# A change to a kernel

A Trainium2 kernel in Tile. Each change is traced through the code before it is run; then its result is given, and at the end why.

## The inputs

From the reference program:

~~~python
D_MODEL = 1024
BATCH = 1
SEQ = 512
DEPTH = 2
CTX_LEN = 256
GRID_W = 64
N_MIXERS = 4
MLP_HIDDEN = 4 * D_MODEL
N_MOD = 6
NORM_EPS = 1e-6
NEG_INF = -1e30
ATTN_HEADS = 16
ATTN_KV_HEADS = 4
ATTN_GROUP = ATTN_HEADS // ATTN_KV_HEADS
HEAD_DIM = D_MODEL // ATTN_HEADS
WINDOW = 128
ATTN_BLOCK = 128
ROPE_BASE = 10000.0
ROPE_AXIS_DIM = HEAD_DIM // 2
ROPE_FREQS = ROPE_AXIS_DIM // 2
GLA_HEADS = 4
GLA_KEY_DIM = D_MODEL // 2
GLA_VAL_DIM = D_MODEL
GLA_DK = GLA_KEY_DIM // GLA_HEADS
GLA_DV = GLA_VAL_DIM // GLA_HEADS
GLA_GATE_RANK = 16
GLA_TAU = 16.0
SCAN_CHUNK = 64
RWKV_HEAD_SIZE = 64
RWKV_HEADS = D_MODEL // RWKV_HEAD_SIZE
RWKV_DECAY_RANK = 64
RWKV_AAA_RANK = 64
RWKV_GATE_RANK = 128
RWKV_LN_EPS = 64e-5
L2_EPS = 1e-12
HGRN_EXPAND = 128
HGRN_HEADS = D_MODEL // HGRN_EXPAND
HGRN_FORGET_DIM = HGRN_HEADS * HGRN_EXPAND
HGRN_IN_DIM = D_MODEL // HGRN_HEADS
N_ATTN_LAYERS = (DEPTH + 3) // N_MIXERS
N_GLA_LAYERS = (DEPTH + 2) // N_MIXERS
DEPTH_2 = 1
CHUNK = 64
def setup_inputs(seed=0):
    out = dict(first_inputs(seed))
    for name, value in second_inputs(seed + 1).items():
        if name != "x":
            out[name + "_2"] = value
    return out
def setup_inputs(seed=0):
    import zlib
    import numpy as np
    out = dict(_drawn_inputs(seed))
    spreads = {}
    factors = {'g_post_mix': 3.098,
     'g_pre_mlp': 3.933,
     'g_post_mlp': 3.417,
     'attn_sink': 8.0,
     'gla_g_norm': 5.267,
     'mix_norm_gain_2': 5.508,
     'b_gate_2': 8.0,
     'q_gain_2': 8.0,
     'k_gain_2': 8.0,
     'rel_bias_2': 7.785,
     'ssm_lambda_re_2': 188.592,
     'ssm_lambda_im_2': 10.226,
     'ssm_log_step_2': 3.302,
     'ssm_b_re_2': 23.326,
     'ssm_b_im_2': 21.641,
     'ssm_c_re_2': 23.464,
     'ssm_c_im_2': 23.508,
     'b_glu_2': 36.629,
     'group_bias_2': 64.0,
     'expert_bias_2': 64.0,
     'ffn_norm_gain_2': 8.0}
    for name, (base, spread) in spreads.items():
        noise = np.random.default_rng([zlib.crc32(name.encode()), seed]).standard_normal(out[name].shape)
        drawn = base * np.exp(spread * noise) if base else spread * noise
        out[name] = jnp.asarray(drawn.astype(out[name].dtype))
    for name, factor in factors.items():
        out[name] = (out[name] * factor).astype(out[name].dtype)
    return out
~~~

## The kernel

This version passes the check below. Parts that the changes do not touch are left out, as marked.

~~~python
import math
from contextlib import ExitStack
import numpy as np
import concourse.bass as bass
import concourse.tile as tile
from concourse import mybir
from concourse.masks import make_identity
F32 = mybir.dt.float32
F32R = mybir.dt.float32r
BF = mybir.dt.bfloat16
I32 = mybir.dt.int32
U32 = mybir.dt.uint32
# ... lines 13 to 16 left out
P = 128
D = 1024
KC = 8
# ... lines 20 to 23 left out
def _unit_in(w, c=256):
    k, n = w.shape
    return np.ascontiguousarray(
        w.reshape(k // P, P, n // c, c).transpose(2, 1, 0, 3).reshape(n // c, P, -1))
def _unit_out(w):
    k, n = w.shape
    return np.ascontiguousarray(
        w.reshape(k // 256, 2, P, n).transpose(0, 2, 1, 3).reshape(k // 256, P, -1))
def _cols(v):
    return np.ascontiguousarray(v.reshape(-1, P).T)
def _rope_tables():
    inv = (10000.0 ** (-np.arange(16, dtype=np.float32) * 2.0 / 32)).astype(np.float32)
    pos = np.arange(L)
    ang = np.stack([(pos // 64).astype(np.float32)[:, None] * inv,
                    (pos % 64).astype(np.float32)[:, None] * inv], axis=1)
    cos, sin = np.cos(ang).astype(np.float32), np.sin(ang).astype(np.float32)
    t = np.zeros((2, P, L), np.float32)
# ... lines 41 to 46 left out
class Small:
    def __init__(self):
        self.parts, self.at, self.n = [], {}, 0
    def add(self, name, a):
        a = np.ascontiguousarray(a, np.float32).reshape(P, -1)
# ... lines 52 to 54 left out
    def array(self):
        return np.concatenate(self.parts, axis=1)
def prep(i):
    o = {}
    g = lambda n: np.asarray(i[n], np.float32)
    s = Small()
    o["x"] = g("x")[0].reshape(4, P, D)
    o["ctx"] = g("ctx")[0].reshape(2, P, D)
    cc = np.zeros((P, KC, 2), np.float32)
    cc[:, :, 0] = g("c")[0].reshape(KC, P).T
# ... lines 65 to 76 stand in the diff
        for half in range(2):
            h = (2 * (t // 4) + half) * 4 + t % 4
            perm += list(range(h * 64, h * 64 + 64))
    o["w_o0"] = _unit_out(g("attn_w_o")[0][perm])
    o["w_in2"] = _unit_in(g("w_in_2")[0])
    o["w_glu"] = _unit_in(g("w_glu_2")[0], 512)
    wb = g("w_branch_2")[0]
    o["w_br"] = np.concatenate([_unit_in(wb[:512], 512), _unit_in(wb[512:], 512)])
    o["w_out2"] = _unit_out(g("w_out_2")[0])
    rows = np.arange(P)[:, None] - (np.arange(512)[None, :] - 384)
    o["rel"] = np.ascontiguousarray(g("rel_bias_2")[0][:, np.clip(rows, -63, 256) + 63])
    gp = lambda a: np.ascontiguousarray(
        a.reshape((16, 2, 64) + a.shape[2:]).transpose((1, 2, 0) + tuple(range(3, a.ndim + 1))).reshape((P, 16) + a.shape[2:]))
    o["ssm_b"] = np.stack([gp(g("ssm_b_re_2")[0]), gp(g("ssm_b_im_2")[0])], axis=1)
    o["ssm_c"] = np.stack([gp(g("ssm_c_re_2")[0].transpose(0, 2, 1)), gp(g("ssm_c_im_2")[0].transpose(0, 2, 1))], axis=1)
    s.add("ssm_lre", gp(g("ssm_lambda_re_2")[0]))
    s.add("ssm_lim", gp(g("ssm_lambda_im_2")[0]))
    s.add("ssm_ls", gp(np.broadcast_to(g("ssm_log_step_2")[0][:, None], (32, 64))))
# ... lines 95 to 98 left out
    s.add("q_gain", np.broadcast_to(g("q_gain_2")[0], (P, 64)))
    s.add("k_gain", np.broadcast_to(g("k_gain_2")[0], (P, 64)))
    wgu = np.concatenate([g("w_e_gate_2")[0], g("w_e_up_2")[0]], axis=2)
    wgu = wgu.reshape(16, 2, 4, P, 512).transpose(0, 1, 3, 2, 4).reshape(16, 2, P, 2048)
    wd = g("w_e_down_2")[0].reshape(16, 1, 2, P, D).transpose(0, 1, 3, 2, 4).reshape(16, 1, P, 2048)
    o["w_e"] = np.concatenate([wgu, wd], axis=1)
    wr = np.concatenate([g("w_group_router_2")[0], g("w_expert_router_2")[0]], axis=1)
    o["w_router"] = np.ascontiguousarray(wr.reshape(KC, P, 20).transpose(1, 0, 2))
    s.add("r_bias", np.broadcast_to(np.concatenate([g("group_bias_2")[0], g("expert_bias_2")[0]]), (P, 20)))
    o["ffn_gain"] = g("ffn_norm_gain_2")[0]
    s.add("ffn_gain", _cols(g("ffn_norm_gain_2")[0]))
    o["gla_in"] = _unit_in(g("gla_w_in")[0])
    o["w_o1"] = _unit_out(g("gla_w_o")[0])
    o["gla_down"] = np.ascontiguousarray(
        g("gla_w_gate_down")[0].reshape(2, KC, P, 16).transpose(2, 1, 0, 3)).reshape(P, KC, 32)
    o["gla_down"] = np.ascontiguousarray(np.concatenate([o["gla_down"]] * 3, axis=2))
    up = np.zeros((P, 2, 512), np.float32)
# ... lines 116 to 121 left out
    s.add("sink", np.broadcast_to(g("attn_sink")[0], (P, 16)))
# ... lines 123 to 125 left out
class Kern:
    def __init__(self, tc, A, at):
        self.tc, self.nc, self.A, self.at = tc, tc.nc, A, at
        self.stack = ExitStack()
        e = self.stack.enter_context
# ... lines 131 to 142 left out
        self.identb = self.c.tile([P, P], BF, name="identb")
# ... lines 144 to 146 left out
        self.sides = {"left": "left", "right": "right"}
        self.mhalf = self.c.tile([P, 4], F32, name="mhalf")
        nc.vector.memset(self.mhalf, -0.5)
    def right(self, name, bufs=1):
        return self.tc.tile_pool(name=name, bufs=bufs, side=self.sides["right"])
    def left(self, name, bufs=1):
        return self.tc.tile_pool(name=name, bufs=bufs, side=self.sides["left"])
    def opened(self, pool):
        st = ExitStack()
        return st.enter_context(pool), st
    def scratch(self, side="right"):
        st = ExitStack()
        self.s = st.enter_context(self.tc.tile_pool(name="scratch", bufs=1, side=side))
        return st
    def residual(self, ctx):
        lat = self.stack.enter_context(self.left("xl"))
        return [(lat if i < 4 else ctx).tile([P, D], F32, name=self.nm("x")) for i in range(6)]
    def sm(self, name):
        a, n = self.at[name]
        return self.small[:, a:a + n]
    def nm(self, s):
        self.n += 1
        return f"{s}_{self.n}"
    def raw(self, ap, tag="raw"):
        r = self.w.tile([P, 2048], F32, tag=tag, name=self.nm("raw"))
        self.loaded = self.nc.sync.dma_start(r, ap).ins
        return r
    def unit(self, ap, r=None, to=None, after=None, pool=False):
        r = self.raw(ap) if r is None else r
        hi, lo = to or (self.w.tile([P, 2048], F32R, tag="w" + x, name=self.nm("w" + x)) for x in ("hi", "lo"))
# ... lines 177 to 201 left out
    def rsqrt(self, ss, n, dim):
# ... lines 203 to 210 left out
        for _ in range(3):
# ... lines 212 to 215 left out
    def sumsq(self, x, n=D):
        ss = self.tiny(1)
        junk = self.s.tile([P, D], BF, tag="junk", name=self.nm("junk"))
        self.nc.scalar.activation(junk[:, :n], x, AF.Square, accum_out=ss)
        return ss
    def prenorm(self, x, scale, shift, h, col, wide=True, dv=0, pool=False):
        nc = self.nc
        hi, lo = h
        r = self.rsqrt(self.sumsq(x), 1, D)
        xn = self.s.tile([P, D], F32, tag="xn", name=self.nm("xn"))
        scaled = nc.vector.tensor_scalar(xn, x, r, None, op0=ALU.mult).ins
        f = self.s.tile([P, KC, P], F32, tag="h", name=self.nm("h"))
        if wide:
            b = self.bank2().rearrange("p (k t) -> p k t", k=KC)
            bs = [b[:, k, :] for k in range(KC)]
        else:
            bs = [b[:, k * P:k * P + P] for b in (self.bank(), self.bank()) for k in range(4)]
        for k, b in enumerate(bs):
            nc.tensor.transpose(b, xn[:, k * P:(k + 1) * P], self.ident)
        for k, b in enumerate(bs):
            if k < dv:
# ... lines 237 to 248 left out
    def postnorm(self, x, y, gate, pool=True):
        nc = self.nc
        ss2 = self.tiny(2)
        w = D // len(y)
        for n, b in enumerate(y):
            junk = self.s.tile([P, D], BF, tag="junk", name=self.nm("junk"))
            nc.scalar.activation(junk[:, :w], b, AF.Square, accum_out=ss2[:, n:n + 1])
# ... lines 256 to 259 left out
        r = self.rsqrt(ss, 1, D)
        if len(y) == 1:
            if not pool:
                nc.vector.scalar_tensor_tensor(y[0], y[0], r, gate, op0=ALU.mult, op1=ALU.mult)
                nc.vector.tensor_add(x, x, y[0])
                return
            nc.gpsimd.tensor_mul(y[0], y[0], gate)
            nc.vector.scalar_tensor_tensor(x, y[0], r, x, op0=ALU.mult, op1=ALU.add)
            return
        for n, b in enumerate(y):
            d = slice(n * w, n * w + w)
            t = self.s.tile([P, D], F32, tag="pn", name=self.nm("pn"))[:, d]
            nc.vector.scalar_tensor_tensor(t, b, r, gate[:, d], op0=ALU.mult, op1=ALU.mult)
            nc.vector.tensor_add(x[:, d], x[:, d], t)
    def mod_init(self):
        nc = self.nc
        self.csil = self.c.tile([P, KC, 32], F32, name="csil")
# ... lines 277 to 282 stand in the diff
        b = self.bank()
        for u in range(2):
            w = self.A[f"w_mod{l}"][4 * m + 2 * half + u]
            if own:
                r = own.tile([P, 2048], F32, tag="mraw", name=self.nm("raw"), bufs=4)
                nc.sync.dma_start(r, w)
            else:
                r = self.raw(w, raws[u])
            for kk in range(2):
                for st in range(4):
                    kc = 4 * kk + st
                    nc.tensor.matmul(b[32 * st:32 * st + 32, u * 256:u * 256 + 256], self.csil[:, kc, :],
                                     r[:, kc * 256:kc * 256 + 256], start=kk == 0, stop=kk == 1,
                                     skip_group_check=True)
        rows = pool.tile([P, 4, P], F32, tag=tag, name=self.nm("rows"), bufs=1)
        nc.scalar.copy(rows, b.rearrange("p (k t) -> p k t", k=4))
        b = self.bank()
        for k in range(4):
            nc.tensor.transpose(b[:, k * P:k * P + P], rows[:, k], self.ident)
        c0 = 8 * m + 4 * half
        v = b.rearrange("p (k s r) -> p k r s", k=4, s=4)[:, :, 0:2, :]
        nc.vector.tensor_reduce(self.modT[l][:, c0:c0 + 4, :], v, axis=AX.X, op=ALU.add)
# ... lines 305 to 310 stand in the diff
        if (l, which) not in self.aff:
            self.aff[l, which] = [self.c.tile([P, 2, KC], F32, name=self.nm("aff")) for _ in range(2)]
        sc, sh = self.aff[l, which]
        gp = self.sm(f"g_pre_{which}{l}")
        at = lambda m: slice(8 * m + ks.start, 8 * m + ks.stop)
        for b in range(2):
            nc.vector.scalar_tensor_tensor(sc[:, b, ks], self.modT[l][:, at(m0 + 1), b], 1.0, gp[:, ks],
                                           op0=ALU.add, op1=ALU.mult)
            nc.vector.tensor_copy(sh[:, b, ks], self.modT[l][:, at(m0), b])
        return sc, sh
    def mod_gate(self, l, which, b, pool):
        nc = self.nc
        m = 2 if which == "mix" else 5
        v = self.tiny(KC)
        nc.vector.tensor_mul(v, self.modT[l][:, 8 * m:8 * m + 8, b], self.sm(f"g_post_{which}{l}"))
        out = pool.tile([P, D], F32, tag=f"gate{b}", name=self.nm("gate"))
        ps = self.bank2()
        for k in range(KC):
            nc.tensor.matmul(ps[:, k * P:k * P + P], v[:, k:k + 1].to_broadcast([P, P]), self.ident,
# ... lines 330 to 332 left out
    def inproj(self, hs, unit, m, outs, kcs=KC):
        wh, wl = unit
        n = wh.shape[1] // kcs
        for kc in range(kcs):
            c = slice(kc * n + m * P, kc * n + m * P + P)
            self.mm3s(outs, wh[:, c], wl[:, c], [h[0][:, kc, :] for h in hs], [h[1][:, kc, :] for h in hs],
# ... lines 339 to 359 left out
def first_norm(K, h):
    nc, A = K.nc, K.A
    hi, lo = h
    K.mod_init()
    with K.left("start") as sp, K.scratch():
        xT = sp.tile([P, KC, NCTX + L], F32, name="xT")
        xs = []
        for i in range(6):
            xs.append(sp.tile([P, D], F32, tag="xi", name=K.nm("x"), bufs=6))
            nc.sync.dma_start(xs[i], A["ctx"][i] if i < 2 else A["x"][i - 2])
        def turned(i, x):
            r = K.rsqrt(K.sumsq(x), 1, D)
            nc.vector.tensor_scalar(x, x, r, None, op0=ALU.mult)
            b = K.bank2().rearrange("p (k t) -> p k t", k=KC)
            for kc in range(KC):
                nc.tensor.transpose(b[:, kc, :], x[:, kc * P:(kc + 1) * P], K.ident)
            nc.scalar.copy(xT[:, :, i * P:i * P + P], b)
# ... lines 377 to 385 left out
        for half in range(2):
            for m in (1, 0):
                K.mod_half(sp, 0, m, half, own=sp)
            raw = K.raw(A["w_qkv"][4 + half])
            sc, sh = K.mod_affine(0, "mix", slice(4 * half, 4 * half + 4))
            for i in range(0 if half else 6):
                turned(i, xs[i])
            for kc in range(4 * half, 4 * half + 4):
                affine(kc)
                if kc % 4 == 0:
                    units.append(K.unit(None, raw))
    return units
def layer0_attn(K):
    tc, nc, A = K.tc, K.nc, K.A
    st = ExitStack()
    rp = st.enter_context(K.right("rope"))
    rope = rp.tile([P, 2, L], F32, name="rope")
    hp = st.enter_context(K.right("h0"))
    h0 = K.pair(hp, "h0", [P, KC, NCTX + L])
# ... lines 405 to 408 left out
    with ExitStack() as left:
        qp = left.enter_context(tc.tile_pool(name="qkv", bufs=1))
        Q = [qp.tile([P, NCTX + L], F32R, name=K.nm("Q")) for _ in range(16)]
        KH = [qp.tile([P, NCTX + L], F32R, name=K.nm("KH")) for _ in range(4)]
        KL = [qp.tile([P, NCTX + L], F32R, name=K.nm("KL")) for _ in range(4)]
        V = qp.tile([P, 6, 256], F32, name="v")
        mask = qp.tile([P, 2, P], BF, name="mask")
# ... lines 416 to 420 left out
        sk = qp.tile([P, 3, 16], BF, name="sk")
        sr = qp.tile([P, 16], F32, name="sr")
        sink3 = qp.tile([3, 16], BF, name="sink3")
        one3 = qp.tile([3, P], BF, name="one3")
        nc.vector.memset(one3, 1.0)
        nc.vector.tensor_copy(sk[:, 0], K.sm("sink"))
        nc.vector.tensor_sub(sr, K.sm("sink"), sk[:, 0])
# ... lines 428 to 432 left out
        with st:
            swap = [(i + 16) % 32 for i in range(32)]
            def qk_chunk(u, m, isq):
# ... lines 436 to 441 left out
                nc.vector.stream_shuffle(t, b[:, 512:], swap)
# ... lines 443 to 464 left out
                    for a, s, o in ((0, lo_, hi_), (1, hi_, lo_)):
                        q = Q[4 * c + 2 * m + a]
                        nc.scalar.copy(q[s], r[s])
                        nc.vector.tensor_sub(q[o], r[s], q[s].bitcast(F32))
        K.ctx_pool, K.ctx_close = K.opened(K.right("xc"))
        K.opool = ExitStack()
# ... lines 471 to 478 stand in the diff
                bl = qb - 2
                w0, w1 = (max(bl - 1, 0), min(bl + 1, 3)) if lat else (0, -1)
                nl = (w1 - w0 + 1) * P
                a0 = 512 - nl
                n = nl + NCTX + 1
                qs = slice(qb * P, qb * P + P)
                nmx, den = K.tiny(4), K.tiny(4)
                pr = []
                if lat and j % 2 == 0:
                    three = K.w.tile([P, 2048], F32, tag="wlo", name=K.nm("p3"))[:, :1926]
                    three = three.rearrange("p (g n) -> p g n", g=3)
                for g in range(4):
# ... lines 491 to 514 left out
                    nc.gpsimd.tensor_mul(p[:, :n - 1], p[:, :n - 1], den[:, g:g + 1].to_broadcast([P, n - 1]))
                    pr.append(p)
                    yield
                done.append((qb, j, pr, den, [2 + w for w in range(w0, w1 + 1)] + [0, 1]))
            def values(*two):
                qb, j, _, _, tiles = two[0]
                nt = len(tiles)
                O = K.bank()
                for c, kt in enumerate(tiles):
                    if c % 2 == 0:
                        n_t[0] += n_t[0] > 0
                        if n_t[0] % 3:
                            w = K.w.tile([P, 2048], F32, tag="whi", name=K.nm("pt"))
# ... lines 528 to 530 left out
                    for i, (_, _, pr, _, _) in enumerate(two):
                        T = K.bank()
                        for g in range(4):
                            nc.tensor.transpose(T[:, g * P:g * P + P], pr[g][:, c * P:c * P + P], K.ident)
                        x = (c % 2 * 2 + i) * 512
                        ts.append(w[:, x:x + 512])
                        if i:
                            nc.vector.tensor_copy(ts[i], T)
                        else:
                            nc.scalar.copy(ts[i], T)
# ... lines 541 to 544 left out
                    if c < nt - 1:
                        yield
# ... lines 547 to 554 left out
            for x in range(12):
                qb, jj = ctx.pop(0) if x % 3 == 2 else lat.pop(0)
                for i in range(2):
                    for n, _ in enumerate(scores(qb, 2 * jj + i)):
                        if n != 1:
                            next(last, None)
                        if n == 1 and (x > 8 or i == 0) and mods:
                            K.mod_half(ap, *mods.pop(0))
                for _ in last:
                    pass
                last = values(*done[-2:])
            n_t[0] = 0
            for _ in last:
# ... lines 568 to 574 stand in the diff
    with K.tc.tile_pool(name="wres", bufs=1, side=K.sides[side]) as wp:
        def split(i, o, t):
            oh = wp.tile([P, KC, P], F32R, tag="oh", name=K.nm("oh"), bufs=2)
            ol = wp.tile([P, KC, P], F32R, tag="ol", name=K.nm("ol"), bufs=2)
            for kcs, x in o if isinstance(o, list) else [(slice(0, KC), o)]:
                nc.scalar.copy(oh[:, kcs], x[:, :, t * P:t * P + P])
                nc.vector.tensor_sub(ol[:, kcs], x[:, :, t * P:t * P + P], oh[:, kcs].bitcast(F32))
            return oh, ol
        us = [pre[u] if pre else K.unit(w_units[u]) for u in range(2)]
        now = split(*tiles[0])
        for u in range(2, 4):
            r = K.raw(w_units[u])
            hi, lo = (wp.tile([P, 2048], F32R, name=K.nm("wr")) for _ in range(2))
# ... lines 588 to 594 left out
        for x, (i, _, _) in enumerate(tiles):
            oh, ol = now
            bs = [K.bank(), K.bank()]
            if halves and x == len(tiles) - 1:
                for n, b in enumerate(bs):
# ... lines 600 to 602 left out
                finish(*last)
                last = i, bs
                break
            for kc in range(KC):
                wh, wl = us[kc // 2]
                n = [slice(0, 512), slice(512, 1024)]
                K.mm3s(bs, oh[:, kc, :], ol[:, kc, :], [wh[:, kc % 2, x] for x in n],
                       [wl[:, kc % 2, x] for x in n], kc == 0, kc == KC - 1)
                if kc == 0 and x + 1 < len(tiles):
                    now = split(*tiles[x + 1])
                if last and kc == cut:
# ... lines 614 to 620 stand in the diff
    where = [(g, t) for g, n in enumerate(nts) for t in range(n)]
    with tc.tile_pool(name="mlp", bufs=1, side=side) as mp, tc.tile_pool(name="mlph", bufs=4, side=side) as hp:
        acc = [mp.tile([P, D], F32, name=K.nm("acc")) for _ in range(ntile)]
        hid = {}
        def squares(pairs, parts):
            for g, c, n, out in parts:
                hh, hl = (x[:, c:c + n] for x in pairs[g])
                f = hp.tile([P, nts[g] * P], F32, tag=f"hf{g}", name=K.nm("hf"), bufs=1)[:, :n]
# ... lines 629 to 632 left out
        hpair = lambda: [K.pair(hp, f"hid{g}", [P, n * P]) for g, n in enumerate(nts)]
        product = lambda u, m, parts: K.inproj([[x[:, :, c:c + n] for x in hs[g]] for g, c, n, _ in parts], u, m,
                                               [p[3] for p in parts])
        def front():
            cut = [(0, 0, 256), (0, 256, 256)] if split else [(g, 0, n * P) for g, n in enumerate(nts)]
            us = [K.unit(A[f"w_mlp_in{l}"][b]) for b in range(2)]
            todo = []
            for b in range(2):
                hid[b] = []
                for m in range(2):
                    if b == 0:
                        outs = [K.bank()[:, :n] for _, _, n in cut]
                    else:
                        ps = K.bank2()
                        outs = [ps[:, i * 512:i * 512 + n] for i, (_, _, n) in enumerate(cut)]
# ... lines 648 to 655 left out
        def first(b):
            u = K.unit(A[f"w_mlp_in{l}"][b])
            hid[b] = []
            for m in range(2):
                ps = K.bank2()
                parts = [(g, 0, n * P, ps[:, g * 512:g * 512 + n * P]) for g, n in enumerate(nts)]
# ... lines 662 to 664 left out
        def second(blocks):
            us = [K.unit(A[f"w_mlp_out{l}"][b]) for b in blocks]
            if blocks[-1] == NB - 1:
                swap()
            ks = [(b, m) for b in blocks for m in range(2)]
            for i, (g, t) in enumerate(where):
                d = slice(t * P, t * P + P)
                bs = [K.bank(), K.bank()]
                for x, (b, m) in enumerate(ks):
                    hh, hl = hid[b][m][g]
                    wh, wl = us[b - blocks[0]]
                    n = [slice(m * D, m * D + 512), slice(m * D + 512, m * D + D)]
                    K.mm3s(bs, hh[:, d], hl[:, d], [wh[:, x] for x in n], [wl[:, x] for x in n],
                           x == 0, x == len(ks) - 1)
                for n in range(2):
                    a = acc[i][:, n * 512:n * 512 + 512]
                    if blocks[0] == 0:
                        nc.scalar.copy(a, bs[n])
                    else:
                        nc.vector.tensor_add(a, a, bs[n])
                if blocks[-1] == NB - 1 and i:
                    finish(i - 1, [acc[i - 1]])
            if blocks[-1] == NB - 1:
                finish(i, [acc[i]])
        front()
        for b in range(1, NB):
            if b > 1:
# ... lines 692 to 702 stand in the diff
    A = K.A
# ... lines 704 to 710 stand in the diff
    pre = lambda i, sc, sh, wide=True, dv=0, pool=False: K.prenorm(X[i], sc[:, i // 4], sh[:, i // 4], h[i // 4], i % 4 * P, wide, dv, pool)
    with K.scratch(), K.right("gate") as gp:
        gates = []
        def finish(i, bs):
            if not gates:
                gates.extend(K.mod_gate(0, "mix", b, gp) for b in range(2))
            K.postnorm(X[i], bs, gates[i // 4])
            if i < 4:
                pre(i, sc, sh, dv=0, pool=i < 3)
# ... lines 720 to 722 left out
        out_full(K, A["w_o0"], [(i, ol, i) for i in range(4)] + [(4 + i, oc, i) for i in range(2)], finish,
                 pre=w_o, loaded=loads)
    K.opool.close()
    h[1] = K.pair(h_close.enter_context(K.left("h1c")), "hc", [P, KC, NCTX])
    with K.scratch(), K.right("gate") as gp:
        for i in (4, 5):
# ... lines 729 to 734 stand in the diff
            hcp, K.hc_close = K.opened(K.left("h2c"))
# ... lines 736 to 743 stand in the diff
    tc, nc, A = K.tc, K.nc, K.A
    v, a, mm = nc.vector, nc.scalar, nc.tensor.matmul
    s = 1.0 / 16.0
    K.opool = ExitStack()
    qk = K.opool.enter_context(K.right("glaqk"))
    zq = qk.tile([P, 4, L], F32, name="zq")
    zk = qk.tile([P, 4, NCTX + L], F32, name="zk")
    st = ExitStack()
    zp = st.enter_context(K.right("gla"))
    zv = zp.tile([P, 6, D], F32, name="zv")
    zd = zp.tile([P, NCTX + L], F32R, name="zd")
    wu = zp.tile([P, 2, 512], F32R, name="wu")
    def v_units(*cs):
        us = [K.unit(A["gla_in"][4 + c]) for c in cs]
        for t in (2, 3, 4, 5, 0, 1):
            bs = [K.bank()[:, :256] for _ in cs]
            K.natproj(hc if t < 2 else hl, t if t < 2 else t - 2, us, bs)
            for c, b in zip(cs, bs):
                a.copy(zv[:, t, c * 256:c * 256 + 256], b)
    with K.right("glaw") as wp:
        v_units(0, 1)
        wf = wp.tile([P, 2, 512], F32, name="wu_f")
        wh = wp.tile([P, 2, 512], F32R, name="wu_h")
        nc.scalar.dma_start(wf, A["gla_up"])
        less = wp.tile([P, 1], F32, name="less")
# ... lines 769 to 777 left out
        wd = [wp.tile([P, KC, 96], t, name=K.nm("wd")) for t in (F32, F32R, F32R)]
# ... lines 779 to 804 left out
    K.hc_close.close()
    pp = st.enter_context(K.right("glap", 2))
    og = pp.tile([P, 4, D], F32, name="og", bufs=1)
    gn = pp.tile([P, 256], F32, name="gla_gn", bufs=1)
    nc.scalar.dma_start(gn, A["gla_gn"][None, :].to_broadcast([P, 256]))
# ... lines 810 to 821 left out
    def decays(h):
        out = []
        for d in range(2):
# ... lines 825 to 849 left out
            v.tensor_sub(y, y, m3[:, 0, :, None].to_broadcast([P, 4, P]))
# ... lines 851 to 863 left out
    def states(h, dec):
# ... lines 865 to 869 left out
        kc_ = hp.tile([P, 4, P], F32, tag="ktc", name=K.nm("ktc"), bufs=1)
        a.copy(kc_, chunks(b))
        kt = []
        for d in range(2):
            lo, e_lm = (0, 2) if d == 0 else (1, 0)
            ke = hp.tile([P, 3, P], F32, tag=f"ke{d}", name=K.nm("ke"), bufs=1)
            v.tensor_mul(ke, chunks(dec[d][1][:, NCTX:])[:, lo:lo + 3],
                         dec[d][2][:, e_lm, lo:lo + 3, None].to_broadcast([P, 3, P]))
# ... lines 878 to 880 left out
            x = hp.tile([P, 3, P], F32, tag=f"kt{d}", name=K.nm("ktl"), bufs=1)
            a.copy(x, chunks(b)[:, :3])
            kt.append((lo, x))
        AT = hp.tile([P, 4, P], F32, tag="AT", name=K.nm("AT"))
# ... lines 885 to 889 left out
        v.tensor_mul(AT, chunks(Af), dbl[:, None, :].to_broadcast([P, 4, P]))
        v.copy_predicated(AT, upi[:, None, :].to_broadcast([P, 4, P]), chunks(Ab))
# ... lines 892 to 897 left out
        S = hp.tile([P, 2, 256], F32, tag="S0", name=K.nm("S"))
# ... lines 899 to 901 left out
        for n in range(4):
            if n < 3:
                b = K.bank()
            for d in range(2):
                c = n if d == 0 else 3 - n
                ST[d][c] = S[d]
                if n < 3:
                    mm(half(b, d), kt[d][1][:, c - kt[d][0]], zv[:, 2 + c, vs], start=True, stop=True)
                    S2 = hp.tile([P, 256], F32, tag=f"S{d}{n}", name=K.nm("S"))
# ... lines 911 to 913 left out
        for d in range(2):
            x = chunks(dec[d][0])
            v.tensor_mul(x, x, dec[d][2][:, 2 * d, :, None].to_broadcast([P, 4, P]))
            qs.append(x)
        return AT, ST, qs
    def output(h, AT, ST, qs):
# ... lines 920 to 922 left out
        for c in range(4):
# ... lines 924 to 927 left out
            junk = hp.tile([P, 256], BF, tag="jk", name=K.nm("jk"))
            a.activation(junk, o, AF.Square, accum_out=ss[:, c:c + 1])
        r = K.rsqrt(ss, 4, 256)
        ys = []
        for c in range(4):
            y = hp.tile([P, 256], F32, tag="y", name=K.nm("y"), bufs=4)
            v.scalar_tensor_tensor(y, O[:, c * 256:c * 256 + 256], r[:, c:c + 1], og[:, c, vs],
                                   op0=ALU.mult, op1=ALU.mult)
            ys.append(y)
        return h, ys
    def turn(h, ys):
        for t, dst in ((0, zq[:, h, :]), (1, zk[:, h, NCTX:])):
            b = K.bank()
# ... lines 941 to 947 stand in the diff
    for c in range(2):
        for m in range(2):
            b = K.bank()
            K.inproj([hl], u, m, [b])
            a.activation(zq[:, 2 * c + m, :], b, AF.Copy, scale=128 ** -0.5)
        u = K.unit(A["gla_in"][(1, 8)[c]])
# ... lines 954 to 960 left out
    K.h_close.close()
    hp = st.enter_context(K.right("glah", 2))
    dbl = hp.tile([P, P], F32, name="dbl", bufs=1)
    v.tensor_scalar(dbl, K.ident, 1.0, None, op0=ALU.add)
    upper = hp.tile([P, P], F32, name="upper", bufs=1)
# ... lines 966 to 968 left out
    upi = hp.tile([P, P], I32, name="upi", bufs=1)
    v.tensor_copy(upi, upper)
    S, Y = {}, {}
    for h in range(6):
        if h < 4:
            S[h] = states(h, dec[h])
        if h == 0:
            zero = K.tiny(1)
            v.tensor_scalar(zero, dec[3][1][2][:, 0, 0:1], 0.0, None, op0=ALU.mult)
            for t in range(4):
# ... lines 979 to 986 stand in the diff
            turn(*Y[h - 2])
    st.close()
    K.mod_affine(1, "mlp")
    return [(slice(2 * h + i, 2 * h + 2 * n - 1 + i, 2), x[:, h:h + n])
            for h, n in ((0, 3), (3, 1)) for i, x in ((0, zq), (1, zk[:, :, NCTX:]))]
def layer1(K, X, h, ssm):
    oT = layer1_mix(K, *h)
    sc, sh = K.aff[1, "mlp"]
    hp, h_close = K.opened(K.left("h3"))
    h3 = K.pair(hp, "hl", [P, KC, L])
    with K.scratch(), K.right("gate") as gp:
        gates = []
        def finish(i, bs):
            if not gates:
                gates.append(K.mod_gate(1, "mix", 0, gp))
            K.postnorm(X[i], bs, gates[0])
            K.prenorm(X[i], sc[:, 0], sh[:, 0], h3, i * P, dv=3 if i > 1 else 0, pool=i < 1)
        out_full(K, K.A["w_o1"], [(i, oT, i) for i in range(4)], finish)
    K.opool.close()
    h = []
    with K.scratch(), K.right("gate") as gp:
        gates2 = []
        def swap():
            gates2.append(K.mod_gate(1, "mlp", 0, gp))
            t_close.close()
            h_close.close()
            ssm.ahead(K.A["w_in2"])
            hp, K.h_close = K.opened(K.left("h4"))
            h.extend(K.pair(hp, "hl", [P, KC, L]))
        def finish2(i, y):
            K.postnorm(X[i], y, gates2[0], i not in (0, 1, 3))
            K.prenorm(X[i], K.sm("mix_gain"), None, h, i * P, dv=2, pool=i < 3)
        tp, t_close = K.opened(K.left("ssmt"))
        mlp(K, 1, [h3], [4], finish2, swap, "right", True, ssm.constants(tp))
    return h
class SSM:
    def __init__(self, K):
        self.K = K
# ... lines 1025 to 1028 left out
    def constants(self, tp):
        K = self.K
        nc, v, a = K.nc, K.nc.vector, K.nc.scalar
        tn = lambda *s: tp.tile([P] + list(s), F32, name=K.nm("st"), bufs=1)
        mul, add, sub = v.tensor_mul, v.tensor_add, v.tensor_sub
# ... lines 1034 to 1041 left out
        step, x, r, c, k, t, u = (tn(16) for _ in range(7))
# ... lines 1043 to 1062 left out
        yield
# ... lines 1064 to 1068 left out
        for n in range(1, 8):
# ... lines 1070 to 1075 left out
            if n == 4:
                yield
# ... lines 1078 to 1091 left out
        yield
        Bb = tn(2, 16, 16)
        w, z = tn(16, 16), tn(16, 16)
        frb, fib = (f[:, :, None].to_broadcast([P, 16, 16]) for f in (fr, fi))
# ... lines 1096 to 1109 left out
        yield
        pw = lambda T, k0, k1: T[:, k0:k1].rearrange("p k i -> p i k")[:, :, :, None].to_broadcast([P, 16, k1 - k0, 16])
        cb = lambda T, n: T[:, :, None, :].to_broadcast([P, 16, n, 16])
        w = tn(16, 9, 16)
        W = w[:, :, 0:8]
        for part in range(2):
            F = tp.tile([P, 16, 8, 16], F32, tag="ssm_F", name=K.nm("F"), bufs=1)
            mul(F, pw(QR, 0, 8), cb(Bb[:, part], 8))
            yield
            mul(W, pw(QI, 0, 8), cb(Bb[:, 1 - part], 8))
            yield
            (sub if part == 0 else add)(F, F, W)
            for q in range(4):
# ... lines 1123 to 1128 left out
                if q % 2:
                    yield
        G = tn(2, 16, 9, 16)
        mul(G[:, 0], pw(PR, 0, 9), cb(C[:, 0], 9))
        yield
        mul(w, pw(PI, 0, 9), cb(C[:, 1], 9))
        yield
        sub(G[:, 0], G[:, 0], w)
        yield
        mul(G[:, 1], pw(PI, 0, 9), cb(C[:, 0], 9))
        yield
        mul(w, pw(PR, 0, 9), cb(C[:, 1], 9))
        yield
# ... lines 1142 to 1144 left out
        yield
# ... lines 1146 to 1161 left out
        for q in range(4):
            v.scalar_tensor_tensor(kk[:, q, 0:16], same, K.sm("ssm_d")[:, q:q + 1], kk[:, q, 0:16], op0=ALU.mult,
# ... lines 1164 to 1166 left out
        nc.gpsimd.dma_start(self.k.rearrange("c g l x -> c g (l x)")[:, :, 0:112],
                            zero[:16, None, :].to_broadcast([16, 32, 112]))
# ... lines 1169 to 1172 left out
        K = self.K
# ... lines 1174 to 1197 left out
    def states(self, zp):
        v, Z = self.K.nc.vector, self.Z
        for j in range(1, 63):
            w = zp.tile([P, 2, 2, 16], F32, tag="ssm_t", name=self.K.nm("t"), bufs=2)
            v.tensor_mul(w, Z[:, j, :, None, :].to_broadcast([P, 2, 2, 16]), self.a8)
            v.tensor_add(Z[:, j + 1], Z[:, j + 1], w[:, 0])
            v.tensor_add(Z[:, j + 1], Z[:, j + 1], w[:, 1])
    def ahead(self, W):
        K = self.K
        yp, self.close = K.opened(K.left("b2y"))
# ... lines 1208 to 1210 left out
        self.sz, self.sz_close = K.opened(K.left("b2s"))
        UT = self.sz.tile([P, 32, 64], F32R, tag="ssm_ut", name="w_u7l")
        flat = lambda x: x.rearrange("p a l -> p (a l)")
        self.us = [K.unit(W[6 + i], to=[flat(x) for x in t], pool=i == 0) for i, t in enumerate((self.ya, (zT, UT)))]
# ... lines 1215 to 1224 left out
    def outputs(self, sp, Q, zT):
        K, Z, UT, G, W3 = self.K, self.Z, self.UT, self.G, self.W3
        nc, a, mm = K.nc, K.nc.scalar, K.nc.tensor.matmul
        b = [K.bank() for _ in range(2)]
# ... lines 1229 to 1251 left out
def block2_mix(K, X, hl, ssm, out):
    tc, nc, A = K.tc, K.nc, K.A
# ... lines 1254 to 1258 left out
    with ExitStack() as left:
        left.push(ssm.close)
        ya, zT = ssm.ya, ssm.yp.tile([P, 4, L], F32, tag="zT", name="zT")
        sz, sz_close = ssm.sz, ssm.sz_close
        zp, z_close = K.opened(K.left("b2"))
# ... lines 1264 to 1266 left out
        with K.right("b2t", 2) as pp, K.right("b2i") as ip:
            qg = pp.tile([P, 64], F32, name="qg", bufs=1)
            v.tensor_scalar(qg, K.sm("q_gain"), 0.125, None, op0=ALU.mult)
            def u_units(*cs):
                us = ssm.us
                for t in range(4):
                    bs = [K.bank()[:, :256] for _ in cs]
# ... lines 1274 to 1278 left out
            def qk_unit(c, after=None):
                w = K.unit(W[c], after=after)
                raw = pp.tile([P, 4, 4, 64], F32, tag="qr", name=K.nm("qr"))
# ... lines 1282 to 1338 left out
        with K.right("at2", 2) as ap:
# ... lines 1340 to 1370 left out
            def values(*two):
# ... lines 1372 to 1376 left out
                for kt in range(4):
                    d = slice(kt * P, 512)
                    pt = ap.tile([P, 2, 512], F32, tag="pt", name=K.nm("pt"))
                    for i, (h, pr, _) in enumerate(two):
                        T = Tbank[i]
# ... lines 1382 to 1416 left out
        K.sides = {"left": "left", "right": "right"}
        K.opool = ExitStack()
# ... lines 1419 to 1442 left out
        with K.left("ssmr", 2) as sp:
# ... lines 1444 to 1446 left out
            for c in range(2):
                w = K.unit(A["w_br"][c])
                for m in range(4):
# ... lines 1450 to 1452 left out
                    if c and m in (2, 3):
                        ssm.outputs(sp, m - 2, zT)
                        turned = parts(m - 2)
# ... lines 1456 to 1490 left out
class Moe:
    CAP = 128
    EXTRA, MOST = 3, 7
    def __init__(self, K, out):
        self.K, self.out = K, out
        nc, v, gp = K.nc, K.nc.vector, K.nc.gpsimd
# ... lines 1497 to 1499 left out
        self.wp = self.st.enter_context(K.left("moew"))
# ... lines 1501 to 1505 left out
        gp.iota(self.slots, pattern=[[1, P]], base=0, channel_multiplier=0, allow_small_or_imprecise_dtypes=True)
        self.xs = one("xs", [P, MOST])
        gp.iota(self.xs, pattern=[[1, MOST]], base=0, channel_multiplier=0, allow_small_or_imprecise_dtypes=True)
        self.pref = one("pref", [P, 4])
        gp.iota(self.pref, pattern=[[-1, 4]], base=4, channel_multiplier=0, allow_small_or_imprecise_dtypes=True)
# ... lines 1511 to 1517 left out
        self.before = one("before", [P, P], BF)
        gp.memset(self.before, 1.0)
        gp.affine_select(self.before, self.before, pattern=[[1, P]], compare_op=ALU.is_gt, fill=0.0, base=0,
                         channel_multiplier=-1)
# ... lines 1522 to 1536 left out
        self.raws, self.sent, self.his, self.xs_ = {}, [], [], []
        self.places = [(self.wp, self.NA), (K.w, 2)]
        self.behind = mybir.DependencyInfo(mybir.DependencyClass.Sync, mybir.DependencyReason.DATA)
        self.after = mybir.DependencyInfo(mybir.DependencyClass.NoSync, mybir.DependencyReason.DATA)
# ... lines 1541 to 1554 left out
            self.ring.append(pool.tile([P, 2048], F32, tag="raw", name=self.K.nm("raw"), bufs=bufs))
# ... lines 1556 to 1566 left out
        self.raws[e, u] = r
    def row(self, x, t):
        K = self.K
# ... lines 1570 to 1589 left out
        K, one = self.K, self.one
# ... lines 1591 to 1715 left out
        K = self.K
# ... lines 1717 to 1727 left out
    def split(self, r):
        K = self.K
        if self.nhi < 3:
            pool = self.more if self.nhi == 2 else K.w
            self.his.append([pool.tile([P, 2048], F32R, tag=t, name=K.nm(t)) for t in ("whi", "wlo")])
# ... lines 1733 to 1741 left out
        K = self.K
# ... lines 1743 to 1755 left out
        K = self.K
# ... lines 1757 to 1764 left out
    def down(self, g, unit, y, at):
        K = self.K
        b = K.bank2()
        bs = [b[:, :512], b[:, 512:]]
# ... lines 1769 to 1773 left out
        K.nc.gpsimd.indirect_dma_start(out=self.out, out_offset=at, in_=y, in_offset=None, compute_op=ALU.add,
                                       bounds_check=L - 1, oob_is_err=False)
    def finish(self, X):
        K = self.K
        nc, tc, A = K.nc, K.tc, K.A
# ... lines 1779 to 1840 left out
    K = Kern(tc, A, at)
# ... lines 1842 to 1844 left out
    K.sides = {"left": "right", "right": "left"}
    block2_mix(K, X, h, ssm, out).finish(X)
    K.stack.close()
def kernel(**inputs):
# ... lines 1849 to 1852 left out
    arrays, A = {}, {}
    for name, a in laid.items():
        a = np.ascontiguousarray(a)
        arrays[f"in_{name}_dram"] = a
        A[name] = nc.dram_tensor(f"in_{name}_dram", a.shape, mybir.dt.from_np(a.dtype), kind="ExternalInput").ap()
# ... lines 1858 to 1862 left out
~~~

## The check

Each version is built for the chip and then run in the instruction-level simulator with its race detector on. The run must end, and the outputs must be finite and agree with the reference within bounds. A version can fail by a data race, a semaphore race, a deadlock, NaN or inf, wrong values, a read of memory that it has not written, or a refusal by the build. The simulator fills memory that was never written with NaN and refuses most reads of bytes that still belong to an earlier tile. Tile gives a tile its slot at its first write; tiles of one tag take their slots in the order in which the code first writes them, while other ready work may be reordered; a deadlock over slots is found when the kernel is built.

## Change 1, to the kernel above

~~~diff
--- before.py
+++ after.py
@@ -65,12 +65,15 @@
     cc[:, :, 1] = g("c_ctx").reshape(KC, P).T
     s.add("c", cc)
     for l in range(2):
-        o[f"w_mod{l}"] = _unit_in(g("w_mod")[l])
         s.add(f"b_mod{l}", _cols(g("b_mod")[l]))
         for n in ("g_pre_mix", "g_post_mix", "g_pre_mlp", "g_post_mlp"):
             s.add(f"{n}{l}", _cols(g(n)[l]))
         o[f"w_mlp_in{l}"] = _unit_in(g("w_mlp_in")[l])
         o[f"w_mlp_out{l}"] = _unit_out(g("w_mlp_out")[l])
+    o["w_mod0"] = _unit_in(g("w_mod")[0][:, :5 * D])
+    turned = lambda w: np.ascontiguousarray(w.T).reshape(-1, P, D)
+    o["w_modT"] = np.concatenate([turned(g("w_mod")[0][:, 5 * D:]), turned(g("w_mod")[1])])
+    o["cc"] = np.stack([g("c")[0], g("c_ctx")])
     o["w_qkv"] = _unit_in(g("attn_w_qkv")[0])
     perm = []
     for t in range(8):
@@ -277,6 +280,7 @@
         nc.vector.memset(self.csil, 0.0)
         nc.scalar.activation(self.csil[:, :, 0:2], self.sm("c").rearrange("p (k b) -> p k b", b=2), AF.Silu)
         self.modT = [self.c.tile([P, 48, 2], F32, name=f"modT{l}") for l in range(2)]
+        nc.vector.memset(self.modT[1], 0.0)
         self.aff = {}
     def mod_half(self, pool, l, m, half, tag="rows", raws=("raw", "raw"), own=None):
         nc = self.nc
@@ -305,6 +309,29 @@
         bm = self.sm(f"b_mod{l}")[:, c0:c0 + 4]
         nc.vector.tensor_add(self.modT[l][:, c0:c0 + 4, :], self.modT[l][:, c0:c0 + 4, :],
                              bm[:, :, None].to_broadcast([P, 4, 2]))
+    def mod_dots(self, gp, wp):
+        nc, v = self.nc, self.nc.vector
+        cb = [gp.tile([P, D], F32, tag=f"gate{b}", name=self.nm("cb")) for b in range(2)]
+        for b in range(2):
+            nc.scalar.dma_start(cb[b], self.A["cc"][b:b + 1, :].to_broadcast([P, D]))
+            nc.scalar.activation(cb[b], cb[b], AF.Silu)
+        n = 0
+        for l, m in [(0, 5)] + [(1, m) for m in range(6)]:
+            bs = range(2 if l == 0 or m < 2 else 1)
+            to = self.modT[l][:, 8 * m:8 * m + 8]
+            for k in range(8):
+                w = wp.tile([P, D], F32, tag="mw", name=self.nm("mw"), bufs=3)
+                nc.gpsimd.dma_start(w, self.A["w_modT"][n])
+                n += 1
+                for b in bs:
+                    junk = self.s.tile([P, D], BF, tag="junk", name=self.nm("junk"))
+                    v.tensor_tensor_reduce(junk, w, cb[b], 1.0, 0.0, ALU.mult, ALU.add, to[:, k, b:b + 1])
+                if k == 7:
+                    to = to[:, :, 0:len(bs)]
+                    v.tensor_add(to, to, self.sm(f"b_mod{l}")[:, 8 * m:8 * m + 8, None].to_broadcast([P, 8, len(bs)]))
+                    if (l, m) == (1, 1):
+                        self.mod_affine(1, "mix")
+                yield
     def mod_affine(self, l, which, ks=slice(0, KC)):
         nc = self.nc
         m0 = 0 if which == "mix" else 3
@@ -471,8 +498,7 @@
         op = K.opool.enter_context(K.right("oT"))
         oc = op.tile([P, KC, NCTX], F32, name="oTc")
         ol = op.tile([P, KC, L], F32, name="oTl")
-        mods = [(0, m, x) for m in (2, 3, 4, 5) for x in range(2)]
-        mods += [(1, m, x) for m in (1, 0) for x in range(2)]
+        mods = [(0, m, x) for m in (2, 3, 4) for x in range(2)]
         with K.right("att", 2) as ap:
             def scores(qb, j):
                 lat = qb >= 2
@@ -568,7 +594,6 @@
                 pass
             w_o = [K.unit(A["w_o0"][u]) for u in range(2)]
             K.mod_affine(0, "mlp")
-            K.mod_affine(1, "mix")
     return oc, ol, w_o
 def out_full(K, w_units, tiles, finish, side="right", pre=(), cut=KC - 1, loaded=None, halves=False):
     nc = K.nc
@@ -614,7 +639,7 @@
                     finish(*last)
             last = i, bs
         finish(*last)
-def mlp(K, l, hs, nts, finish, swap, side, split=False, filler=None):
+def mlp(K, l, hs, nts, finish, swap, side, split=False, filler=None, steps=2):
     tc, nc, A = K.tc, K.nc, K.A
     NB = 16
     ntile = sum(nts)
@@ -692,11 +717,11 @@
                 first(b)
             if b < NB - 1:
                 second([b - 1])
-            if filler and b == 1:
+            if l and b == 1:
                 z = hp.tile([P, nts[0] * P], F32, tag="hf0", name=K.nm("hf"), bufs=1)
                 nc.vector.memset(z[:, 0:1], 0.0)
                 K.anchor = z[:, 0:1]
-            for _ in range(2 if filler else 0):
+            for _ in range(steps):
                 next(filler, None)
         second([NB - 2, NB - 1])
 def layer0(K):
@@ -704,7 +729,6 @@
     oc, ol, w_o = layer0_attn(K)
     X = K.residual(K.ctx_pool)
     sc, sh = K.aff[0, "mlp"]
-    sc1, sh1 = K.aff[1, "mix"]
     h = [None, None]
     hp, h_close = K.opened(K.left("h1l"))
     h[0] = K.pair(hp, "hl", [P, KC, L])
@@ -729,6 +753,7 @@
             pre(i, sc, sh, False)
         gates2 = []
         def swap():
+            mw_close.close()
             gates2.extend(K.mod_gate(0, "mlp", b, gp) for b in range(2))
             h_close.close()
             hp, K.h_close = K.opened(K.left("h2l"))
@@ -736,8 +761,9 @@
             h[:] = [K.pair(hp, "hl", [P, KC, L]), K.pair(hcp, "hc", [P, KC, NCTX])]
         def finish2(i, y):
             K.postnorm(X[i], y, gates2[i // 4])
-            pre(i, sc1, sh1, dv=2, pool=i < 4)
-        mlp(K, 0, list(h), [4, 2], finish2, swap, "right")
+            pre(i, *K.aff[1, "mix"], dv=2, pool=i < 4)
+        mw, mw_close = K.opened(K.left("mw"))
+        mlp(K, 0, list(h), [4, 2], finish2, swap, "right", filler=K.mod_dots(gp, mw), steps=4)
     K.ctx_close.close()
     return X[:4], h
 def layer1_mix(K, hl, hc):
@@ -941,7 +967,6 @@
             for c in range(4):
                 nc.tensor.transpose(b[:, c * P:c * P + P], ys[c][:, t * P:t * P + P], K.ident)
             a.copy(dst, b)
-    mods = [(1, m, x) for m in (2, 4, 3, 5) for x in range(2)]
     dec = {}
     tc.keep_in_program_order(a.preload_act_table_set("natural_log_exp_and_others"))
     u = K.unit(A["gla_in"][0])
@@ -979,8 +1004,6 @@
                 a.activation(og[:, t, :], og[:, t, :], AF.Silu, bias=zero)
                 o = og[:, t, :].rearrange("p (h x) -> p h x", h=4)
                 v.tensor_mul(o, o, gn[:, None, :].to_broadcast([P, 4, 256]))
-        for i in range((2, 2, 1, 1, 1, 1)[h]):
-            K.mod_half(hp, *mods.pop(0), tag="ktc", raws=(("whi", "wlo"), ("raw", "raw"))[i])
         if 1 <= h < 5:
             Y[h - 1] = output(h - 1, *S[h - 1])
         if h >= 2:
~~~

### Trace

1. The hunks, in order.
   - `prep`: `w_mod0` keeps its first 5·D columns, `w_mod1` disappears, and `w_modT` and `cc` appear.
   - `mod_init`: memset of `modT[1]`.
   - `mod_dots`: new generator. It uses tags `gate0`/`gate1` in `gp`, tag `mw` (3 slots) in `wp`, tag `junk` in scratch, columns of `modT`, DMAs issued from scalar and gpsimd, and VectorE reductions.
   - `layer0_attn`: `mods` shrinks to m = 2, 3, 4 of layer 0, and `mod_affine(1, "mix")` goes.
   - `mlp`: gains `steps`, the anchor depends on `l`, and `next(filler, None)` runs always.
   - `layer0`: `sc1, sh1` go, pool `mw` opens on the left and closes in `swap`, and `finish2` reads `K.aff[1, "mix"]`.
   - `layer1_mix`: `mods` and its `mod_half` calls go.

2. Is every remaining index of `w_mod0` inside it? `_unit_in` of [1024, 5120] gives 20 units. `mod_half` reads `4 * m + 2 * half + u`, at most 16+2+1 = 19 for m = 4. `first_norm` takes m = 1 and 0. The printed calls with l = 1 are both removed, so nothing printed asks for `w_mod1`.

3. Shapes of the new arrays. `turned` of [1024, 1024] gives [8, 128, 1024], and of [1024, 6144] gives [48, 128, 1024], 56 in all. The generator takes 7 values of (l, m) times 8 values of k, so n runs 0 to 55. The concatenation order is layer 0 m = 5, then layer 1 m = 0..5, the loop order. `cc` stacks `g("c")[0]` and `g("c_ctx")`. The shape of `c_ctx` is not printed; `reshape(KC, P)` shows 1024 elements, and a flat vector stacks to [2, 1024].

4. Does a dot land in the right place? Tile `w` has partition p = output column 128k+p of block m, and free index = input channel. `cb[b]` holds silu of condition b on all partitions, with b = 0 for `c` and b = 1 for `c_ctx`, as in `csil`. The accumulator goes to `to[:, k, b:b + 1]`, which is `modT[l][p, 8m+k, b]`. The transposes of `mod_half` fill the same place, and `_cols` gives the bias at [p, 8m+k]. The values agree. Products are scaled by 1.0 and summed from 0.0 in fp32.

5. Bias add. At k = 7, all eight columns of the block have been written. `to[:, :, 0:len(bs)]` is [P, 8, 2] or [P, 8, 1], and the bias broadcasts to the same shape. It is added once per block, and `to` is rebuilt for the next m.

6. Does someone read a column never written? For l = 1, m ≥ 2 only b = 0 is written. `mod_affine(1, "mlp")` reads m = 3 and 4 for both b. `nc.vector.memset(self.modT[1], 0.0)` has filled b = 1, giving `sc` = gain and `sh` = 0, and `layer1` uses only `sc[:, 0]`. `mod_gate(1, ..., 0, gp)` reads b = 0 for m = 2 and 5. Closed by the memset.

7. Does the generator finish in time? `for b in range(1, NB)` has 15 trips of 4 steps, 60 in all. There are 56 yields, so the 57th step ends it, in the last trip (steps 57 to 60). First trip: `cb` loads and k = 0..3 of (0, 5). Second trip: k = 4..7 and the bias. Block (1, 1) ends at step 24, in trip b = 6, and calls `mod_affine(1, "mix")`. `second([NB - 2, NB - 1])` comes after the loop. Only there do `swap` and `finish2` run, so `mod_gate(0, "mlp", b, gp)` sees both conditions of m = 5, and `K.aff[1, "mix"]` exists.

8. Are the layer 0 values needed earlier still there? Six entries of `mods` remain. At x = 0..5 with i = 0, `n == 1` pops one each, so all are taken before `K.mod_affine(0, "mlp")` reads m = 3, 4. `mod_gate(0, "mix")` reads m = 2.

9. Slots of `gate0`/`gate1`, one each. `cb` tiles are first written at step 1 and last read by step 56. The next tile of each tag is the gate in `swap`, written later in code. Its wait is on earlier dots, whose own inputs do not depend on the gate. No cycle.

10. Slots of `mw`. DMA n needs dots n−3 done, and those need DMA n−3 and `cb`, all earlier. Could a gpsimd DMA waiting on VectorE block Pool work which VectorE needs first? Such Pool work, if issued later in code, feeds only later VectorE instructions; the awaited dots are earlier in code. For a cycle the scheduler would have to invert one tag's order. The `junk` tag has one slot, nobody reads it, and each new tile waits only for the previous writer.

11. Pool order. Left stack: `xl`, `h1l`, `h1c`, `mw`. `swap` runs `mw_close.close()` before `h_close.close()`, last in first out. The generator is exhausted, so no `mw` tile is made after the close, and Tile orders later users of those bytes behind the dots.

12. Space, with `mw` at 3·4 = 12 KiB new. Left: 16+32+16+12 = 76 KiB. Right: ctx 8, scratch 10, gate 8, acc 24, mlph 27 (hf 3, hidden pairs 24), making 77. K.w at two slots each of raw, whi and wlo would be 48. That is 201 KiB, against roughly 208 usable by the Trainium skill's SBUF page. Constants (`small`, identities, `csil`, `modT`) look like a few KiB, but the K.w slot counts and several constant pools are in lines left out, so the byte sum cannot be formed. After the close, `h2l` and `h2c` take what `h1` gave back. Tight, no overflow shown.

13. Legality. The reduction has two fp32 SBUF inputs and a `[P, 1]` fp32 accumulator. Both inputs begin at partition 0, so the different-quadrant hazard of the Trainium skill's VectorE page does not arise. The bf16 `junk` is only the elementwise output; the sum goes to fp32. The builder's argument order for this call is not visible. Loads of `w` are fp32 to fp32 in contiguous rows, plain copies. `cc` is a repeated source, which the Trainium skill's DMA page permits.

14. The shared `mlp`. Layer 1 passes `ssm.constants(tp)` with `steps=2`, as before. `if l and b == 1` keeps its anchor and gives layer 0 none. Both calls now pass a filler, so `next` never meets None.

15. `layer1_mix` after removal. Tag `ktc` keeps its user `kc_`, and nothing waits on the removed rows. `K.mod_affine(1, "mlp")` reads values finished in layer 0's MLP. PSUM: the new dots use no bank, and the removed calls only free some.

16. Weighing. No certain fault is found. What remains open is space in layer 0's MLP and the reduction call's form. The riskiest new access is the gate tile over `cb`, with its read of `modT[0]` m = 5. It is closed by `for _ in range(steps)` giving 60 steps for 56 yields before the final `second`. The forecast is a pass.

Verdict before the run: it passes the check (chance of passing: 79 in 100).

### Result

The version passed the check. It also gave the right result on a Trainium2 chip.

## Why change 1 passed

A near version read memory that it had not written, or went out of bounds:

~~~text
RuntimeError: Attempt to read data for sbuf tensor modT1_96 (id: 15) accessed memory that's uninitialized
~~~

From that version to this one:

~~~diff
--- before.py
+++ after.py
@@ -281,4 +281,5 @@
         nc.scalar.activation(self.csil[:, :, 0:2], self.sm("c").rearrange("p (k b) -> p k b", b=2), AF.Silu)
         self.modT = [self.c.tile([P, 48, 2], F32, name=f"modT{l}") for l in range(2)]
+        nc.vector.memset(self.modT[1], 0.0)
         self.aff = {}
     def mod_half(self, pool, l, m, half, tag="rows", raws=("raw", "raw"), own=None):
~~~

`mod_dots` no longer fills layer 1's modulation for both conditions: `bs = range(2 if l == 0 or m < 2 else 1)` leaves condition 1 unwritten for m = 2 to 5. The removed `mod_half` calls had written both, since their reduction covers `self.modT[l][:, c0:c0 + 4, :]`.

One later reader still takes both. `K.mod_affine(1, "mlp")` loops `for b in range(2)` and reads `self.modT[l][:, at(m0 + 1), b]` and `self.modT[l][:, at(m0), b]` with m0 = 3, that is, column blocks 4 and 3 at b = 1.

`nc.vector.memset(self.modT[1], 0.0)` supplies those bytes. The resulting scale is the gain and the shift is 0. They are harmless because `layer1` passes only `sc[:, 0], sh[:, 0]` to `prenorm`.

The near version lacks only this memset, and the simulator refused a read of `modT1_96` as uninitialized. The message names the tensor, not the instruction. The likely reader is this call: `mod_affine(1, "mix")` reads blocks 0 and 1, written for both conditions, the bias add is cut to `len(bs)`, and the printed layer 1 gates use b = 0. The rule comes from the check and the message: an unwritten read like this one fails even where its result is unused.

The trace in hindsight. Step 6 decided it: it named the unwritten b = 1 columns, the call that reads them, and the memset that closes the read. Step 16 ranked the gate tile over `cb` as the riskiest access instead, so the closing summary does not name the place where the near version broke. The recounts hold: 15 trips of 4 steps give 60 for 56 yields, block (1, 1) ends at step 24 in trip b = 6, and the partial space sum is 76 + 77 + 48 = 201 KiB. Step 12 rested on K.w slot counts and constant pools in left-out lines, and step 13 left the argument order of `tensor_tensor_reduce` open. The passing build and run settle both doubts for this version, and the separate chip run gave the right result.

To carry over. When a replacement producer writes fewer columns of a shared tile than the old one, list every later reader's index range, including values computed and then discarded, and check that something writes each column first.
